# Hybrid layer: causal attention beside gated convolution, then squared-ReLU MLP

A Trainium2 kernel in Tile, and a series of changes to it. Each change is traced through the code, then its result is given.

The kernel normalises 512 rows of `x`, projects them into a gated 31-tap convolution branch and eight attention heads, mixes both through `w_out`, and adds a squared-ReLU MLP and a final norm. Every matrix product is three float32r matmuls over high and low halves (`mm3`, written out in `scores`), with weight units loaded into four `raw` slots and, except for four resident units, split into three `wh` and three `wl` slots. The attention phase is a list of events sorted by `place`; under `tc.manual_schedule()` each engine receives its instructions in that order. PSUM tiles take eight one-bank slots, and convolution taps are drained from the `bgq` queues while matmuls run. Data dependencies and slot releases are synchronised by the framework, so a tile's first write into a reused slot waits until the older tile in that slot has had its last use.

## The inputs

The reference program's inputs, by name, type and shape:

~~~text
x: float32 [1, 512, 1024]
g_mix_norm: float32 [1, 1024]
w_in: float32 [1, 1024, 2560]
b_glu: float32 [1, 1024]
w_dw: float32 [1, 31, 1, 512]
b_dw: float32 [1, 512]
g_conv_ln: float32 [1, 512]
b_conv_ln: float32 [1, 512]
w_out: float32 [1, 1024, 1024]
g_mlp_norm: float32 [1, 1024]
w_mlp_in: float32 [1, 1024, 4096]
w_mlp_out: float32 [1, 4096, 1024]
g_final: float32 [1024]
~~~

## The kernel

This version passes the check below.

~~~python
from collections import deque
from contextlib import ExitStack
import numpy as np
import concourse.bass as bass
import concourse.tile as tile
from concourse import mybir
from concourse._compat import with_exitstack
F32 = mybir.dt.float32
FR = mybir.dt.float32r
AF = mybir.ActivationFunctionType
OP = mybir.AluOpType
AX = mybir.AxisListType
P = 128
D = 1024
S = 512
NT = S // P
KD = D // P
AW = 512
CW = 512
NH = 8
HD = 64
HALF = 8
DFF = 4096
TAPS = 31
EPS = 1e-6
MASKED = -(2.0 ** 127)
POOL_BLOCKS = (0, 2)
CHUNK = 8
LAG = 3
PSTEP = 384
PCOLS = 1664
WARM = 24
C_BG = 0
C_BDW = 8
C_GLN = 12
C_BLN = 16
C_WDW = 20
C_COS = C_WDW + 4 * TAPS
C_SIN = C_COS + NT * HALF
C_G = C_SIN + NT * HALF
C_END = C_G + KD
@with_exitstack
def hybrid_layer(ctx: ExitStack, tc: tile.TileContext, x, pack, w_in, w_out, g_mlp, w1, w2, g_fin, out):
    nc = tc.nc
    perm = ctx.enter_context(tc.tile_pool(name="perm", bufs=1))
    psum = ctx.enter_context(tc.tile_pool(name="psum", bufs=8, space=bass.MemoryType.PSUM))
    ctx.enter_context(tc.manual_schedule())
    def acc(name):
        return psum.tile([P, 512], F32, tag="ps", name=name)
    def bank(name):
        return psum.tile([P, 512], F32, tag="ps", name=name)
    def f32(ap):
        return ap.bitcast(F32)
    def stat(name):
        return perm.tile([P, 1], F32, tag="st", name=name, bufs=32)
    def colblock(w, c):
        return w[:, c * P:(c + 1) * P].rearrange("(a p) b -> p a b", p=P)
    def rowpair(w, k, c0):
        return w[k * P:(k + 2) * P, c0:c0 + 512].rearrange("(a p) b -> p a b", p=P)
    srcs = []
    for i in range(4):
        srcs += [colblock(w_in, 16 + i), colblock(w_in, 12 + i)]
    for w in range(3):
        srcs += [rowpair(w_in, k, w * AW) for k in range(0, KD, 2)]
    for k0 in (0, 4):
        for hf in range(2):
            srcs += [rowpair(w_out, k, hf * 512) for k in (k0, k0 + 2)]
    for c in range(DFF // P // CHUNK):
        srcs += [colblock(w1, c * CHUNK + b) for b in range(CHUNK)]
        for hf in range(2):
            srcs += [rowpair(w2, c * CHUNK + k, hf * 512) for k in range(0, CHUNK, 2)]
    raws, parts = {}, {}
    RAW, SPL = 4, 3
    def load_unit():
        n = len(raws)
        if n < len(srcs):
            raw = perm.tile([P, 1024], F32, tag="raw", name=f"raw{n}", bufs=RAW)
            nc.sync.dma_start(raw.rearrange("p (a b) -> p a b", a=srcs[n].shape[1]), srcs[n])
            raws[n] = raw
    def split_unit(hi_eng=None):
        n = len(parts)
        if n < len(srcs):
            hi = perm.tile([P, 1024], FR, tag="wh", name=f"wh{n}", bufs=SPL)
            lo = perm.tile([P, 1024], FR, tag="wl", name=f"wl{n}", bufs=SPL)
            if hi_eng is nc.vector:
                nc.vector.tensor_copy(hi, raws[n])
            else:
                nc.scalar.copy(hi, raws[n])
            nc.vector.tensor_sub(lo, raws[n], f32(hi))
            a = srcs[n].shape[1]
            parts[n] = (hi.rearrange("p (a b) -> p a b", a=a), lo.rearrange("p (a b) -> p a b", a=a))
            load_unit()
    def resident_unit(hi, lo):
        n = len(parts)
        raw = raws[n].rearrange("p (a b) -> p a b", a=srcs[n].shape[1])
        nc.scalar.copy(hi, raw)
        nc.vector.tensor_sub(lo, raw, f32(hi))
        parts[n] = None
        nunit[0] += 1
        load_unit()
    nunit = [0]
    def unit(ahead=2):
        n = nunit[0]
        nunit[0] += 1
        while len(parts) < min(n + 1 + ahead, len(srcs)):
            split_unit()
        return parts[n]
    bgq = {"dve": deque(), "pool": deque()}
    credit = {"dve": 0.0, "pool": 0.0}
    share = {"dve": 0.6, "pool": 0.97}
    def background(us):
        for e, q in bgq.items():
            credit[e] += us * share[e]
            while q and credit[e] >= q[0][0]:
                cost, fn = q.popleft()
                credit[e] -= cost
                fn()
            if not q:
                credit[e] = min(credit[e], 0.0)
    def mm3(ps, sh, sl, mh, ml, first, last):
        nc.tensor.matmul(ps, sh, mh, start=first, stop=False)
        nc.tensor.matmul(ps, sh, ml, start=False, stop=False)
        nc.tensor.matmul(ps, sl, mh, start=False, stop=last)
        background(3 * mh.shape[-1] / 2400)
    xt = [perm.tile([P, D], F32, tag="x", name=f"x{t}", bufs=NT) for t in range(NT)]
    pk = perm.tile([P, C_END], F32, name="pk")
    for t in range(2):
        nc.sync.dma_start(xt[t], x[t * P:(t + 1) * P, :])
    nc.sync.dma_start(pk, pack)
    load_unit()
    load_unit()
    for t in range(2, NT):
        nc.sync.dma_start(xt[t], x[t * P:(t + 1) * P, :])
    load_unit()
    load_unit()
    mhalf = perm.tile([P, 1], F32, name="mhalf")
    nc.gpsimd.memset(mhalf, -0.5)
    ident = perm.tile([P, P], F32, name="ident")
    nc.gpsimd.memset(ident, 1.0)
    nc.gpsimd.affine_select(ident, ident, pattern=[[-1, P]], base=0, channel_multiplier=1,
                            compare_op=OP.is_equal, fill=0.0)
    warm = bank("warm")
    for _ in range(WARM):
        nc.tensor.transpose(warm[:, 0:P], ident, ident)
    identr = perm.tile([P, P], FR, name="identr")
    nc.vector.tensor_copy(identr, ident)
    maskf = perm.tile([P, P], F32, name="maskf")
    nc.gpsimd.memset(maskf, 0.0)
    nc.gpsimd.affine_select(maskf, maskf, pattern=[[-1, P]], base=0, channel_multiplier=1,
                            compare_op=OP.is_ge, fill=MASKED)
    maskr = perm.tile([P, P], FR, name="maskr")
    nc.vector.tensor_copy(maskr, maskf)
    def rsqrt_of(ssq, scale, add, name):
        ms = stat(f"ms_{name}")
        nc.gpsimd.tensor_scalar(ms, ssq, scale, add, op0=OP.mult, op1=OP.add)
        r = stat(f"r_{name}")
        nc.gpsimd.tensor_tensor(r, ms, mhalf, op=OP.pow)
        return r
    phA = ExitStack()
    pa = phA.enter_context(tc.tile_pool(name="pa", bufs=1))
    xh = perm.tile([P, KD, S], FR, tag="xh", name="xh")
    xl = perm.tile([P, KD, S], FR, tag="xl", name="xl")
    def norm1(t):
        xn = pa.tile([P, D], F32, tag="ptah", name=f"xn{t}", bufs=2)
        ssq = stat(f"ssq{t}")
        nc.scalar.activation(xn, xt[t], AF.Square, accum_out=ssq)
        r = rsqrt_of(ssq, 1.0 / D, EPS, f"n1{t}")
        nc.vector.tensor_scalar(xn, xt[t], r, None, op0=OP.mult)
        return xn
    KORD = (0, 2, 4, 6, 1, 3, 5, 7)
    def transpose_half(xns, hf):
        banks = [acc(f"tx{hf}{b}") for b in range(4)]
        for s in range(2):
            for c in KORD:
                nc.tensor.transpose(banks[c // 2][:, (c % 2) * 256 + s * P:(c % 2) * 256 + (s + 1) * P],
                                    xns[s][:, c * P:(c + 1) * P], ident)
        for c in KORD:
            tp = banks[c // 2][:, (c % 2) * 256:(c % 2 + 1) * 256]
            g = pk[:, C_G + c:C_G + c + 1]
            h, l = xh[:, c, hf * 256:(hf + 1) * 256], xl[:, c, hf * 256:(hf + 1) * 256]
            nc.scalar.activation(h, tp, AF.Copy, scale=g)
            nc.vector.scalar_tensor_tensor(l, tp, g, f32(h), op0=OP.mult, op1=OP.subtract)
    def block(ps, w, mh, ml, cols=slice(0, S)):
        for n, k in enumerate(KORD):
            mm3(ps[:, cols], w[0][:, k], w[1][:, k], mh[:, k, cols], ml[:, k, cols], n == 0, n == KD - 1)
    H0, H1 = slice(0, S // 2), slice(S // 2, S)
    xns = [norm1(0), norm1(1)]
    split_unit()
    transpose_half(xns, 0)
    split_unit()
    xns = [norm1(2), norm1(3)]
    hins, accs = {}, {}
    def wtap(i, j):
        c = C_WDW + i * TAPS + j
        return pk[:, c:c + 1]
    def conv_dve(i, j):
        if j == 0:
            nc.vector.tensor_scalar(accs[i], hins[i][:, 0:S], wtap(i, 0), pk[:, C_BDW + i:C_BDW + i + 1],
                                    op0=OP.mult, op1=OP.add)
        else:
            nc.vector.scalar_tensor_tensor(accs[i], hins[i][:, j:j + S], wtap(i, j), accs[i],
                                           op0=OP.mult, op1=OP.add)
    def conv_pool(i, j):
        if j == 0:
            nc.gpsimd.tensor_scalar(accs[i], hins[i][:, 0:S], wtap(i, 0), pk[:, C_BDW + i:C_BDW + i + 1],
                                    op0=OP.mult, op1=OP.add)
        else:
            tmp = pa.tile([P, S], F32, tag="ctmp", name=f"ct{i}_{j}", bufs=3)
            nc.scalar.activation(tmp, hins[i][:, j:j + S], AF.Copy, scale=wtap(i, j))
            nc.gpsimd.tensor_tensor(accs[i], accs[i], tmp, op=OP.add)
    def glu(i, zg, za):
        sg = pa.tile([P, S], F32, tag="sg", name=f"sg{i}", bufs=1)
        nc.scalar.activation(sg, zg, AF.Sigmoid, bias=pk[:, C_BG + 4 + i:C_BG + 5 + i])
        hin = pa.tile([P, TAPS - 1 + S], F32, tag="hin", name=f"hin{i}", bufs=4)
        nc.gpsimd.memset(hin[:, 0:TAPS - 1], 0.0)
        nc.vector.scalar_tensor_tensor(hin[:, TAPS - 1:], za, pk[:, C_BG + i:C_BG + i + 1], sg,
                                       op0=OP.add, op1=OP.mult)
        hins[i] = hin
        accs[i] = pa.tile([P, S], F32, tag="acc", name=f"acc{i}", bufs=4)
        e, fn, cost = ("pool", conv_pool, 1.33) if i in POOL_BLOCKS else ("dve", conv_dve, 0.67)
        for j in range(TAPS):
            bgq[e].append((cost, lambda i=i, j=j: fn(i, j)))
    z = [bank(f"u{n}") for n in range(3)]
    w = [unit(0), unit(1)]
    block(z[0], w[0], xh, xl, H0)
    block(z[1], w[1], xh, xl, H0)
    transpose_half(xns, 1)
    w.append(unit(0))
    block(z[2], w[2], xh, xl, H0)
    for n in range(3):
        block(z[n], w[n], xh, xl, H1)
        if n == 1:
            glu(0, z[0], z[1])
            split_unit()
    for n in range(3, 8):
        zn = bank(f"u{n}")
        block(zn, unit(), xh, xl)
        z.append(zn)
        if n % 2:
            glu(n // 2, z[n - 1], z[n])
    qTh = pa.tile([P, 4, S], FR, name="qTh")
    qTl = pa.tile([P, 4, S], FR, name="qTl")
    kTh = pa.tile([P, 4, S], FR, name="kTh")
    kTl = pa.tile([P, 4, S], FR, name="kTl")
    vh = pa.tile([P, NT, AW], FR, name="vh")
    vl = pa.tile([P, NT, AW], FR, name="vl")
    def kmajor(banks, mh, ml, k, w, kk, first, last):
        for t in range(NT):
            ts = slice(t * P, (t + 1) * P)
            mm3(banks[t], mh[:, k, ts], ml[:, k, ts], w[0][:, kk], w[1][:, kk], first, last)
    def rope(nm, t, ps):
        qf = pa.tile([P, AW], F32, tag="pr", name=f"{nm}f{t}", bufs=LAG + 1)
        nc.scalar.activation(qf, ps, AF.Copy, scale=HD ** -0.5 if nm == "q" else 1.0)
        qv = qf.rearrange("p (h d) -> p h d", h=NH)
        cos = pk[:, C_COS + t * HALF:C_COS + (t + 1) * HALF].unsqueeze(1).to_broadcast([P, NH, HALF])
        sin = pk[:, C_SIN + t * HALF:C_SIN + (t + 1) * HALF].unsqueeze(1).to_broadcast([P, NH, HALF])
        rt = pa.tile([P, 4, NH, HALF], F32, tag="rope", name=f"rp{nm}{t}", bufs=1)
        x1, x2 = qv[:, :, 0:HALF], qv[:, :, HALF:2 * HALF]
        nc.vector.tensor_tensor(rt[:, 0], x1, cos, op=OP.mult)
        nc.vector.tensor_tensor(rt[:, 1], x2, sin, op=OP.mult)
        nc.vector.tensor_tensor(rt[:, 2], x2, cos, op=OP.mult)
        nc.vector.tensor_tensor(rt[:, 3], x1, sin, op=OP.mult)
        nc.vector.tensor_tensor(x1, rt[:, 0], rt[:, 1], op=OP.subtract)
        nc.vector.tensor_tensor(x2, rt[:, 2], rt[:, 3], op=OP.add)
        return qf
    def rope_transpose(nm, t, qf):
        tp = bank(f"tp{nm}{t}")
        for p in range(4):
            nc.tensor.transpose(tp[:, p * P:(p + 1) * P], qf[:, p * P:(p + 1) * P], ident)
        h, l = (qTh, qTl) if nm == "q" else (kTh, kTl)
        tv = tp.rearrange("p (a b) -> p a b", a=4)
        hs, ls = h[:, :, t * P:(t + 1) * P], l[:, :, t * P:(t + 1) * P]
        nc.scalar.copy(hs, tv)
        nc.vector.tensor_sub(ls, tv, f32(hs))
    def project(nm, late):
        banks = [acc(f"{nm}{t}") for t in range(NT)]
        for kp in range(0, KD, 2):
            w = unit()
            for kk in range(2):
                kmajor(banks, xh, xl, kp + kk, w, kk, kp + kk == 0, kp + kk == KD - 1)
                if late:
                    late.popleft()()
        return banks
    def roped(nm, banks):
        qfs = [rope(nm, t, banks[t]) for t in range(NT)]
        return deque(lambda t=t: rope_transpose(nm, t, qfs[t]) for t in range(NT))
    share["dve"] = 0.7
    qb = project("q", deque())
    share["dve"] = 0.42
    kb = project("k", roped("q", qb))
    late = roped("k", kb)
    share["dve"] = 0.2
    vb = [acc(f"v{t}") for t in range(NT)]
    for kp in range(0, KD, 2):
        w = unit(1) if kp < 2 else None
        for kk in range(2):
            k = kp + kk
            if kp < 2:
                kmajor(vb, xh, xl, k, w, kk, k == 0, False)
                late.popleft()()
                late.popleft()()
    slots = [(h, qt) for h in range(NH) for qt in range(NT)]
    scored, probs, pT, tps = {}, {}, {}, {}
    def scores(h, qt):
        p, r0 = h // 2, (h % 2) * HD
        rows = slice(r0, r0 + HD)
        n = (qt + 1) * P
        qs = slice(qt * P, (qt + 1) * P)
        sp = bank(f"s{h}{qt}")
        qh, ql = qTh[rows, p, qs], qTl[rows, p, qs]
        kh, kl = kTh[rows, p, 0:n], kTl[rows, p, 0:n]
        nc.tensor.matmul(sp[:, 0:n], qh, kh, start=True, stop=False)
        nc.tensor.matmul(sp[:, 0:n], qh, kl, start=False, stop=False)
        nc.tensor.matmul(sp[:, 0:n], ql, kh, start=False, stop=False)
        nc.tensor.matmul(sp[:, qs], identr, maskr, start=False, stop=True)
        nm = stat(f"nm{h}{qt}")
        scored[h, qt] = sp, nm
    def row_max(h, qt):
        n = (qt + 1) * P
        sp, nm = scored[h, qt]
        nc.vector.tensor_reduce(nm, sp[:, 0:n], AX.X, OP.max, negate=True)
    def exponentials(h, qt):
        n = (qt + 1) * P
        sp, nm = scored.pop((h, qt))
        pr = pa.tile([P, S], F32, tag="pr", name=f"pr{h}{qt}", bufs=LAG + 1)
        sm = stat(f"sm{h}{qt}")
        nc.scalar.activation(pr[:, 0:n], sp[:, 0:n], AF.Exp, bias=nm, accum_out=sm)
        probs[h, qt] = pr, sm
    def normalise(h, qt):
        n = (qt + 1) * P
        pr, sm = probs[h, qt]
        rs = stat(f"rs{h}{qt}")
        nc.vector.reciprocal(rs, sm)
        nc.gpsimd.tensor_scalar(pr[:, 0:n], pr[:, 0:n], rs, 1.0, op0=OP.mult, op1=OP.mult)
    def prob_transpose(h, qt):
        pr, _ = probs.pop((h, qt))
        tp = bank(f"pt{h}{qt}")
        for j in range(qt + 1):
            nc.tensor.transpose(tp[:, j * P:(j + 1) * P], pr[:, j * P:(j + 1) * P], ident)
        tps[h, qt] = tp
    def key_tiles(pt, qt):
        back = 256 if qt == 3 else 0
        c0 = qt * P - back
        v = pt[:, c0:c0 + PSTEP * (qt + 1)].rearrange("p (a b) -> p a b", b=PSTEP)
        return v[:, :, back:back + P]
    def prob_high(h, qt):
        tp = tps[h, qt]
        if qt == 0:
            pT[h] = [pa.tile([P, PCOLS], FR, tag="ptah", name=f"ph{h}", bufs=2),
                     pa.tile([P, PCOLS], FR, tag="ptal", name=f"pl{h}", bufs=2)]
        nc.scalar.copy(key_tiles(pT[h][0], qt), tp[:, 0:(qt + 1) * P].rearrange("p (a b) -> p a b", b=P))
    def prob_low(h, qt):
        ph, pl = pT[h]
        tv = tps.pop((h, qt))[:, 0:(qt + 1) * P].rearrange("p (a b) -> p a b", b=P)
        nc.vector.tensor_sub(key_tiles(pl, qt), tv, f32(key_tiles(ph, qt)))
    mix, outs = {}, {}
    def values(h):
        p = h // 2
        ph, pl = pT.pop(h)
        op = bank(f"o{h}")
        outs[h] = op
        cs = slice(p * P, (p + 1) * P)
        for j in range(NT):
            q0 = j * P
            seen = slice(PSTEP * j + q0, PSTEP * j + S)
            mm3(op[:, q0:], vh[:, j, cs], vl[:, j, cs], ph[:, seen], pl[:, seen], j == 0, j == NT - 1)
    def mix_high(h):
        rows = slice((h % 2) * HD, (h % 2 + 1) * HD)
        nc.scalar.copy(mix["h"][rows, h // 2], outs[h][rows])
    def mix_low(h):
        p, rows = h // 2, slice((h % 2) * HD, (h % 2 + 1) * HD)
        op = outs.pop(h)
        nc.vector.tensor_sub(mix["l"][rows, p], op[rows], f32(mix["h"][rows, p]))
    ys = {}
    cps, cbs, lnr, yT = {}, {}, {}, {}
    def ln_transpose(t):
        cps[t] = acc(f"cp{t}")
        for i in range(4):
            nc.tensor.transpose(cps[t][:, i * P:(i + 1) * P], accs[i][:, t * P:(t + 1) * P], ident)
    def ln_stats(t):
        st = perm.tile([P, 6], F32, tag="bn", name=f"bn{t}", bufs=2)
        nc.vector.bn_stats(st, cps[t])
        mv = perm.tile([P, 2], F32, tag="mv", name=f"mv{t}", bufs=2)
        nc.vector.bn_aggr(mv, st)
        lnr[t] = mv, rsqrt_of(mv[:, 1:2], 1.0, EPS, f"ln{t}")
    def ln_scale(t):
        mv, r = lnr.pop(t)
        ys[t] = pa.tile([P, CW], F32, tag="hin", name=f"y{t}", bufs=4)
        nc.vector.tensor_scalar(ys[t], cps.pop(t), mv[:, 0:1], r, op0=OP.subtract, op1=OP.mult)
    def ln_back(i):
        cbs[i] = bank(f"cb{i}")
        for t in range(NT):
            nc.tensor.transpose(cbs[i][:, t * P:(t + 1) * P], ys[t][:, i * P:(i + 1) * P], ident)
    def ln_store(i):
        yT[i] = pa.tile([P, S], F32, tag="acc", name=f"yT{i}", bufs=4)
        nc.scalar.copy(yT[i], cbs.pop(i))
    def swish(i):
        nc.scalar.activation(yT[i], yT[i], AF.Silu, bias=pk[:, C_BLN + i:C_BLN + i + 1],
                             scale=pk[:, C_GLN + i:C_GLN + i + 1])
        nc.vector.tensor_copy(mix["h"][:, 4 + i], yT[i])
        nc.vector.tensor_sub(mix["l"][:, 4 + i], yT[i], f32(mix["h"][:, 4 + i]))
    events = []
    def at(place, fn, *args):
        events.append((place, len(events), fn, args))
    U = {}
    def take(n):
        U[n] = unit(0)
    def vmm(k, t):
        w, ts = U[17 + (k - 2) // 2], slice(t * P, (t + 1) * P)
        mm3(vb[t], xh[:, k, ts], xl[:, k, ts], w[0][:, k % 2], w[1][:, k % 2], False, k == KD - 1)
    def v_store(t):
        nc.scalar.copy(vh[:, t], vb[t])
        nc.vector.tensor_sub(vl[:, t], vb[t], f32(vh[:, t]))
    def mix_tiles():
        mix["h"] = perm.tile([P, KD, S], FR, tag="xh", name="mixh")
        mix["l"] = perm.tile([P, KD, S], FR, tag="xl", name="mixl")
    y0, y1 = {}, {}
    def omm(y, t, k, w, kk):
        if t not in y:
            y[t] = acc(f"y0{t}") if y is y0 else bank(f"y1{t}")
        ts = slice(t * P, (t + 1) * P)
        mm3(y[t], mix["h"][:, k, ts], mix["l"][:, k, ts], U[w][0][:, kk], U[w][1][:, kk], k == 0, False)
    def tap(e):
        if bgq[e]:
            bgq[e].popleft()[1]()
    NS = len(slots)
    for i, s in enumerate(slots):
        at(i, scores, *s)
        at(i + 0.2, row_max, *s)
        at(i + 0.6, exponentials, *s)
        at(i + 1.25, normalise, *s)
        at(i + LAG + 0.15, prob_transpose, *s)
        at(i + LAG + 0.4, prob_high, *s)
        at(i + LAG + 0.55, prob_low, *s)
    at(0, take, 17)
    at(0.7, split_unit)
    at(0.7, take, 18)
    at(3.2, split_unit)
    at(3.2, take, 19)
    for j in range(24):
        at(0.3 + j / 3, vmm, 2 + j // 4, j % 4)
    share["dve"] = share["pool"] = 0.0
    for i in range(10):
        at(i + 0.7, tap, "dve")
        at(i + 0.3, tap, "pool")
    at(7.9, mix_tiles)
    for t in range(NT):
        at(8.1 + 0.4 * t, v_store, t)
    for n, place in ((20, 5.7), (21, 18.7), (22, 22.7), (23, 30.6)):
        at(place, split_unit)
        at(place, take, n)
    for j in range(4):
        at(10.4 + 1.5 * j, ln_transpose, j)
        at(10.7 + 1.5 * j, ln_stats, j)
        at(11.5 + 1.5 * j, ln_scale, j)
        at(18.3 + j, ln_back, j)
        at(18.8 + j, ln_store, j)
    for h in range(NH):
        p = max(10.2, 4 * h + 8.3)
        at(p, values, h)
        at(p + 0.9, mix_high, h)
        at(p + 1.1, mix_low, h)
    for k in range(3):
        for j, d in enumerate((0.4, 1.7, 3.4)):
            at(8 * k + 14 + d, omm, y0, j, k, 20 + k // 2, k % 2)
    for k, place in enumerate((28.6, 29.4, 33.5)):
        at(place, omm, y0, 3, k, 20 + k // 2, k % 2)
    for t, place in enumerate((34.5, 35.5, 37, 38)):
        for k in range(3):
            at(place + 0.2 * k, omm, y1, t, k, 22 + k // 2, k % 2)
    for i in range(4):
        at(34.5 + i / 2, swish, i)
    for t in range(NT):
        at(39 + t / 4, omm, y0, t, 3, 21, 1)
        at(40 + t / 4, omm, y1, t, 3, 23, 1)
    events.sort(key=lambda e: e[:2])
    for _, _, fn, args in events:
        fn(*args)
    phA.close()
    pm = ctx.enter_context(tc.tile_pool(name="pm", bufs=1, reuse_waits="tile"))
    gml = perm.tile([P, D], F32, tag="gbc", name="gmlpbc", bufs=1)
    nc.scalar.dma_start(gml, bass.AP(tensor=g_mlp.tensor, offset=g_mlp.offset, ap=[[0, P], [1, D]]))
    c0 = {}
    def half_ssq(t, name):
        hn = pm.tile([P, D], F32, tag="ostage", name=f"{name}{t}", bufs=2)
        ssq = stat(f"ssq0{name}{t}")
        nc.scalar.activation(hn[:, 0:512], xt[t][:, 0:512], AF.Square, accum_out=ssq)
        c0[t] = stat(f"c0{name}{t}")
        nc.gpsimd.tensor_scalar(c0[t], ssq, 1.0 / D, EPS, op0=OP.mult, op1=OP.add)
    def norm(t, g, name, meanwhile=None, done=None):
        hn = pm.tile([P, D], F32, tag="ostage", name=f"{name}n{t}", bufs=2)
        ssq = stat(f"ssq1{name}{t}")
        nc.scalar.activation(hn[:, 512:], xt[t][:, 512:], AF.Square, accum_out=ssq)
        r = rsqrt_of(ssq, 1.0 / D, c0[t], f"{name}{t}")
        if meanwhile:
            meanwhile()
        for hf in range(2):
            cols = slice(hf * 512, (hf + 1) * 512)
            nc.vector.scalar_tensor_tensor(hn[:, cols], xt[t][:, cols], r, g[:, cols], op0=OP.mult, op1=OP.mult)
            if done:
                done(hn, t, cols)
        return hn
    ff = {}
    def ff_tiles(c):
        ff["h"] = pm.tile([P, CHUNK, S], FR, tag="ffh", name=f"ffh{c}")
        ff["l"] = pm.tile([P, CHUNK, S], FR, tag="ffl", name=f"ffl{c}")
    hTh = pm.tile([P, KD, S], FR, name="hTh")
    hTl = pm.tile([P, KD, S], FR, name="hTl")
    ff_tiles("w")
    for n in range(0, CHUNK, 2):
        resident_unit(ff["h"][:, n:n + 2], ff["l"][:, n:n + 2])
    def transpose_tile(t, src):
        tps = [acc(f"th{t}{b}") for b in range(2)]
        for c in range(KD):
            nc.tensor.transpose(tps[c // 4][:, (c % 4) * P:(c % 4 + 1) * P], src[:, c * P:(c + 1) * P], ident)
        return tps
    def store_tile(t, tps):
        for b, tp in enumerate(tps):
            h = hTh[:, 4 * b:4 * b + 4, t * P:(t + 1) * P]
            l = hTl[:, 4 * b:4 * b + 4, t * P:(t + 1) * P]
            tv = tp.rearrange("p (a b) -> p a b", a=4)
            nc.scalar.copy(h, tv)
            nc.vector.tensor_sub(l, tv, f32(h))
    hns = []
    for t in range(NT):
        for hf, ps in ((0, y0[t]), (1, y1[t])):
            cols = slice(hf * 512, (hf + 1) * 512)
            for k in range(4, KD):
                j = hf * 4 + k - 4
                ts = slice(t * P, (t + 1) * P)
                mm3(ps, mix["h"][:, k, ts], mix["l"][:, k, ts], ff["h"][:, j], ff["l"][:, j], False, k == KD - 1)
                if t and hf == 1 and k == 6:
                    th = transpose_tile(t - 1, hns[t - 1])
            if hf == 0 and t < 3:
                split_unit()
            nc.vector.tensor_add(xt[t][:, cols], xt[t][:, cols], ps)
            if hf == 0:
                half_ssq(t, "h")
        if t:
            hns.append(norm(t, gml, "h", lambda: store_tile(t - 1, th)))
        else:
            hns.append(norm(t, gml, "h"))
    NCH = DFF // P // CHUNK
    def relu_square(c, b, ps):
        rl = pm.tile([P, S], F32, tag="rl", name=f"rl{c}_{b}", bufs=2)
        nc.scalar.activation(rl, ps, AF.Relu)
        sq = pm.tile([P, S], F32, tag="sq", name=f"sq{c}_{b}", bufs=2)
        nc.vector.tensor_mul(sq, rl, rl)
        nc.scalar.copy(ff["h"][:, b], sq)
        nc.vector.tensor_sub(ff["l"][:, b], sq, f32(ff["h"][:, b]))
    def store(ot, t, cols):
        nc.sync.dma_start(out[t * P:(t + 1) * P, cols], ot[:, cols])
    gfi = None
    for c in range(NCH):
        ff_tiles(c)
        b0 = 0
        if c == 0:
            w = [unit(0) for n in range(3)]
            z = [bank(f"ff0_{n}") for n in range(3)]
            for n in range(3):
                block(z[n], w[n], hTh, hTl, H0)
                if n == 1:
                    store_tile(3, transpose_tile(3, hns[3]))
            for n in range(3):
                block(z[n], w[n], hTh, hTl, H1)
                relu_square(c, n, z[n])
                if n < 2:
                    split_unit()
            b0 = 3
            gfi = perm.tile([P, D], F32, tag="gbc", name="gfinbc", bufs=1)
            nc.scalar.dma_start(gfi, bass.AP(tensor=g_fin.tensor, offset=g_fin.offset, ap=[[0, P], [1, D]]))
        for b in range(b0, CHUNK):
            ps = bank(f"ff{c}_{b}")
            block(ps, unit(), hTh, hTl)
            relu_square(c, b, ps)
        def zmm(ps, k, t, w, first, last):
            ts = slice(t * P, (t + 1) * P)
            mm3(ps, ff["h"][:, k, ts], ff["l"][:, k, ts], w[0][:, k % 2], w[1][:, k % 2], first, last)
        for hf in range(2):
            cols = slice(hf * 512, (hf + 1) * 512)
            banks = [acc(f"z{c}{hf}{t}") for t in range(NT)]
            final = c == NCH - 1 and hf == 1
            tail = CHUNK - 4 if final else CHUNK
            for kp in range(0, tail, 2):
                w = unit()
                for k in (kp, kp + 1):
                    for t in range(NT):
                        zmm(banks[t], k, t, w, k == 0, k == CHUNK - 1)
            if not final:
                for t in range(NT):
                    nc.vector.tensor_add(xt[t][:, cols], xt[t][:, cols], banks[t])
                    if c == NCH - 1:
                        half_ssq(t, "f")
                continue
            w = [unit(0), unit(1)]
            for t in range(NT):
                for k in range(tail, CHUNK):
                    zmm(banks[t], k, t, w[(k - tail) // 2], False, k == CHUNK - 1)
                nc.vector.tensor_add(xt[t][:, cols], xt[t][:, cols], banks[t])
                norm(t, gfi, "f", done=store)
def _rope_tables():
    inv = np.float32(500000.0) ** (-np.arange(HALF, dtype=np.float32) * np.float32(2.0) / np.float32(2 * HALF))
    ang = np.arange(S, dtype=np.float32)[:, None] * inv.astype(np.float32)[None, :]
    return np.cos(ang).astype(np.float32), np.sin(ang).astype(np.float32)
def kernel(x, g_mix_norm, w_in, b_glu, w_dw, b_dw, g_conv_ln, b_conv_ln, w_out, g_mlp_norm, w_mlp_in,
           w_mlp_out, g_final):
    import concourse.bacc as bacc
    from concourse.bass_utils import run_bass_kernel_spmd
    def arr(a):
        return np.ascontiguousarray(np.asarray(a))
    pack = np.empty((P, C_END), np.float32)
    pack[:, C_BG:C_BG + 8] = arr(b_glu).reshape(8, P).T
    pack[:, C_BDW:C_BDW + 4] = arr(b_dw).reshape(4, P).T
    pack[:, C_GLN:C_GLN + 4] = arr(g_conv_ln).reshape(4, P).T
    pack[:, C_BLN:C_BLN + 4] = arr(b_conv_ln).reshape(4, P).T
    pack[:, C_WDW:C_COS] = arr(w_dw).reshape(TAPS, 4, P).transpose(2, 1, 0).reshape(P, 4 * TAPS)
    cos, sin = _rope_tables()
    pack[:, C_COS:C_SIN] = cos.reshape(NT, P, HALF).transpose(1, 0, 2).reshape(P, NT * HALF)
    pack[:, C_SIN:C_G] = sin.reshape(NT, P, HALF).transpose(1, 0, 2).reshape(P, NT * HALF)
    pack[:, C_G:C_END] = arr(g_mix_norm).reshape(KD, P).T
    arrays = {
        "x": arr(x).reshape(S, D),
        "pack": pack,
        "w_in": arr(w_in).reshape(D, -1),
        "w_out": arr(w_out).reshape(D, D),
        "g_mlp": arr(g_mlp_norm).reshape(1, D),
        "w1": arr(w_mlp_in).reshape(D, DFF),
        "w2": arr(w_mlp_out).reshape(DFF, D),
        "g_fin": arr(g_final).reshape(1, D),
    }
    nc = bacc.Bacc("TRN2", target_bir_lowering=False, num_devices=1)
    args = [nc.dram_tensor(n, a.shape, F32, kind="ExternalInput").ap() for n, a in arrays.items()]
    args.append(nc.dram_tensor("out", (S, D), F32, kind="ExternalOutput").ap())
    with tile.TileContext(nc) as tc:
        hybrid_layer(tc, *args)
    r = run_bass_kernel_spmd(nc, [arrays], core_ids=[0])
    return r.results[0]["out"].reshape(1, S, D)
~~~

## The check

Each version is built for the chip and then run in the instruction-level simulator with its race detector on. The run must end, and the outputs must be finite and agree with the reference within bounds. A version can fail by a data race (a PSUM bank conflict among them), a semaphore race, a deadlock, NaN or inf, wrong values, a read of memory that it has not written, or a refusal by the build. The simulator fills memory that was never written with NaN and refuses most reads of bytes that still belong to an earlier tile. Tile gives a tile its slot at its first write; tiles of one tag take their slots in the order in which the code first writes them, while other ready work may be reordered; a deadlock over slots is found when the kernel is built.

## Change 1, to the kernel above

~~~diff
--- before.py
+++ after.py
@@ -43,10 +43,10 @@
 def hybrid_layer(ctx: ExitStack, tc: tile.TileContext, x, pack, w_in, w_out, g_mlp, w1, w2, g_fin, out):
     nc = tc.nc
     perm = ctx.enter_context(tc.tile_pool(name="perm", bufs=1))
-    psum = ctx.enter_context(tc.tile_pool(name="psum", bufs=8, space=bass.MemoryType.PSUM))
+    psum = ctx.enter_context(tc.tile_pool(name="psum", bufs=4, space=bass.MemoryType.PSUM))
     ctx.enter_context(tc.manual_schedule())
     def acc(name):
-        return psum.tile([P, 512], F32, tag="ps", name=name)
+        return psum.tile([P, 512], F32, tag="acc", name=name)
     def bank(name):
         return psum.tile([P, 512], F32, tag="ps", name=name)
     def f32(ap):
@@ -450,11 +450,11 @@
         at(place, split_unit)
         at(place, take, n)
     for j in range(4):
-        at(10.4 + 1.5 * j, ln_transpose, j)
-        at(10.7 + 1.5 * j, ln_stats, j)
-        at(11.5 + 1.5 * j, ln_scale, j)
-        at(18.3 + j, ln_back, j)
-        at(18.8 + j, ln_store, j)
+        at(9.8 + j, ln_transpose, j)
+        at(10.1 + j, ln_stats, j)
+        at(11 + j, ln_scale, j)
+        at(14.3 + j, ln_back, j)
+        at(14.8 + j, ln_store, j)
     for h in range(NH):
         p = max(10.2, 4 * h + 8.3)
         at(p, values, h)
@@ -487,13 +487,11 @@
         nc.scalar.activation(hn[:, 0:512], xt[t][:, 0:512], AF.Square, accum_out=ssq)
         c0[t] = stat(f"c0{name}{t}")
         nc.gpsimd.tensor_scalar(c0[t], ssq, 1.0 / D, EPS, op0=OP.mult, op1=OP.add)
-    def norm(t, g, name, meanwhile=None, done=None):
+    def norm(t, g, name, done=None):
         hn = pm.tile([P, D], F32, tag="ostage", name=f"{name}n{t}", bufs=2)
         ssq = stat(f"ssq1{name}{t}")
         nc.scalar.activation(hn[:, 512:], xt[t][:, 512:], AF.Square, accum_out=ssq)
         r = rsqrt_of(ssq, 1.0 / D, c0[t], f"{name}{t}")
-        if meanwhile:
-            meanwhile()
         for hf in range(2):
             cols = slice(hf * 512, (hf + 1) * 512)
             nc.vector.scalar_tensor_tensor(hn[:, cols], xt[t][:, cols], r, g[:, cols], op0=OP.mult, op1=OP.mult)
@@ -510,12 +508,11 @@
     for n in range(0, CHUNK, 2):
         resident_unit(ff["h"][:, n:n + 2], ff["l"][:, n:n + 2])
     def transpose_tile(t, src):
-        tps = [acc(f"th{t}{b}") for b in range(2)]
-        for c in range(KD):
-            nc.tensor.transpose(tps[c // 4][:, (c % 4) * P:(c % 4 + 1) * P], src[:, c * P:(c + 1) * P], ident)
-        return tps
-    def store_tile(t, tps):
-        for b, tp in enumerate(tps):
+        for b in range(2):
+            tp = acc(f"th{t}{b}")
+            for j in range(4):
+                c = 4 * b + j
+                nc.tensor.transpose(tp[:, j * P:(j + 1) * P], src[:, c * P:(c + 1) * P], ident)
             h = hTh[:, 4 * b:4 * b + 4, t * P:(t + 1) * P]
             l = hTl[:, 4 * b:4 * b + 4, t * P:(t + 1) * P]
             tv = tp.rearrange("p (a b) -> p a b", a=4)
@@ -536,10 +533,7 @@
             nc.vector.tensor_add(xt[t][:, cols], xt[t][:, cols], ps)
             if hf == 0:
                 half_ssq(t, "h")
-        if t:
-            hns.append(norm(t, gml, "h", lambda: store_tile(t - 1, th)))
-        else:
-            hns.append(norm(t, gml, "h"))
+        hns.append(norm(t, gml, "h"))
     NCH = DFF // P // CHUNK
     def relu_square(c, b, ps):
         rl = pm.tile([P, S], F32, tag="rl", name=f"rl{c}_{b}", bufs=2)
@@ -559,8 +553,7 @@
             z = [bank(f"ff0_{n}") for n in range(3)]
             for n in range(3):
                 block(z[n], w[n], hTh, hTl, H0)
-                if n == 1:
-                    store_tile(3, transpose_tile(3, hns[3]))
+            transpose_tile(3, hns[3])
             for n in range(3):
                 block(z[n], w[n], hTh, hTl, H1)
                 relu_square(c, n, z[n])
@@ -597,7 +590,7 @@
                 for k in range(tail, CHUNK):
                     zmm(banks[t], k, t, w[(k - tail) // 2], False, k == CHUNK - 1)
                 nc.vector.tensor_add(xt[t][:, cols], xt[t][:, cols], banks[t])
-                norm(t, gfi, "f", done=store)
+                norm(t, gfi, "f", store)
 def _rope_tables():
     inv = np.float32(500000.0) ** (-np.arange(HALF, dtype=np.float32) * np.float32(2.0) / np.float32(2 * HALF))
     ang = np.arange(S, dtype=np.float32)[:, None] * inv.astype(np.float32)[None, :]
~~~

The change gives `acc` its own four-slot PSUM tag beside a four-slot `ps`, brings the `ln_*` events forward, and folds `store_tile` into `transpose_tile`. Two things are to be checked: whether each `acc` slot passing from `vb` to `cps` to `y0` is released before its next first write must proceed, and whether `hTh` and `hTl` hold tile 3 before the `H1` blocks read them.

The last `vmm` stands at place 7.97, and `v_store` reads `vb` at 8.1, 8.5, 8.9 and 9.3. `ln_transpose` first writes `cps` at 9.8, 10.8, 11.8 and 12.8, and `ln_scale` reads them last at 11 to 14. `y0` tiles open at 14.4, 15.7, 17.4 and 28.6. Every release stands earlier in the code than the write that needs it, so no wait closes a circle. The `ps` tag never passes four: score, `pt`, `o2` and `cbs[2]` at 16.3, and `y1[0]` to `y1[2]` with `o7` at 37. The taps are complete too: 54 of 62 leave each queue before the events, and eight `tap` calls finish by 7.7.

`H0` covers tiles 0 and 1, `H1` tiles 2 and 3. `transpose_tile(2, ...)` runs at `t` = 3. `transpose_tile(3, hns[3])` stands between the two loops and now contains `nc.scalar.copy(h, tv)` and `nc.vector.tensor_sub(l, tv, f32(h))`, so columns 384 to 511 are written before `H1` reads them. `norm(t, gfi, "f", store)` binds `store` to the fourth parameter, `done`.

Verdict: it passes the check.

Result: the version passed the check.

## Change 2, on top of change 1

~~~diff
--- before.py
+++ after.py
@@ -43,10 +43,10 @@
 def hybrid_layer(ctx: ExitStack, tc: tile.TileContext, x, pack, w_in, w_out, g_mlp, w1, w2, g_fin, out):
     nc = tc.nc
     perm = ctx.enter_context(tc.tile_pool(name="perm", bufs=1))
-    psum = ctx.enter_context(tc.tile_pool(name="psum", bufs=4, space=bass.MemoryType.PSUM))
+    psum = ctx.enter_context(tc.tile_pool(name="psum", bufs=8, space=bass.MemoryType.PSUM))
     ctx.enter_context(tc.manual_schedule())
     def acc(name):
-        return psum.tile([P, 512], F32, tag="acc", name=name)
+        return psum.tile([P, 512], F32, tag="ps", name=name)
     def bank(name):
         return psum.tile([P, 512], F32, tag="ps", name=name)
     def f32(ap):
@@ -446,25 +446,23 @@
     at(7.9, mix_tiles)
     for t in range(NT):
         at(8.1 + 0.4 * t, v_store, t)
-    for n, place in ((20, 5.7), (21, 18.7), (22, 22.7), (23, 30.6)):
+    for n, place in ((20, 5.7), (21, 18.7), (22, 22.7), (23, 30.5)):
         at(place, split_unit)
         at(place, take, n)
     for j in range(4):
-        at(9.8 + j, ln_transpose, j)
-        at(10.1 + j, ln_stats, j)
-        at(11 + j, ln_scale, j)
-        at(14.3 + j, ln_back, j)
-        at(14.8 + j, ln_store, j)
+        at(10.4 + 1.5 * j, ln_transpose, j)
+        at(10.7 + 1.5 * j, ln_stats, j)
+        at(11.5 + 1.5 * j, ln_scale, j)
+        at(18.3 + j, ln_back, j)
+        at(18.8 + j, ln_store, j)
     for h in range(NH):
         p = max(10.2, 4 * h + 8.3)
         at(p, values, h)
         at(p + 0.9, mix_high, h)
         at(p + 1.1, mix_low, h)
     for k in range(3):
-        for j, d in enumerate((0.4, 1.7, 3.4)):
+        for j, d in enumerate((0.4, 1.4, 2.7, 3.4)):
             at(8 * k + 14 + d, omm, y0, j, k, 20 + k // 2, k % 2)
-    for k, place in enumerate((28.6, 29.4, 33.5)):
-        at(place, omm, y0, 3, k, 20 + k // 2, k % 2)
     for t, place in enumerate((34.5, 35.5, 37, 38)):
         for k in range(3):
             at(place + 0.2 * k, omm, y1, t, k, 22 + k // 2, k % 2)
@@ -527,7 +525,7 @@
                 ts = slice(t * P, (t + 1) * P)
                 mm3(ps, mix["h"][:, k, ts], mix["l"][:, k, ts], ff["h"][:, j], ff["l"][:, j], False, k == KD - 1)
                 if t and hf == 1 and k == 6:
-                    th = transpose_tile(t - 1, hns[t - 1])
+                    transpose_tile(t - 1, hns[t - 1])
             if hf == 0 and t < 3:
                 split_unit()
             nc.vector.tensor_add(xt[t][:, cols], xt[t][:, cols], ps)
~~~

The change returns all PSUM tiles to one eight-slot tag, delays the `ln_*` events, and spreads the `omm` calls for `y0[3]` across the slots like the other three. Two things are to be checked: whether eight `ps` slots suffice while `y0` stays open beside score, `pt`, `o`, `cbs` and `y1` tiles, and whether `U[20]` has its last read before unit 23 takes its `wh` and `wl` slots.

`y0` tiles open at 14.4, 15.4, 16.7 and 17.4 and stay live past the events. A score tile lives from x.0 to x.6, a `pt` from x.15 to x.55, an `o` for 1.1 places, a `cbs` for 0.5. At 20.3 the live tiles are four `y0`, score, `pt`, `o3` and `cbs[2]`: eight. At 21.3 `o3` still awaits `mix_low` at 21.4, and with `cbs[3]` the count is eight again. At 37 there are four `y0`, `y1[0]`, `y1[1]`, `o7` and `y1[2]`; `o7` ends at 37.4, before `y1[3]` at 38. Earlier, `vb` with score and `pt` makes six. No ninth tile is needed, and each reused slot is released by earlier code.

`U[20]` serves `k` = 0 and 1. The `k` = 1 calls stand at 22.4, 23.4, 24.7 and 25.4. Units 17 to 19 are last read by 7.97, so units 20, 21 and 22 fill the three slots by 22.7. Unit 23 is split at 30.5, after 25.4, so unit 20's slots are free for it.

Verdict: it passes the check.

Result: the version passed the check.

## Change 3, on top of change 2

~~~diff
--- before.py
+++ after.py
@@ -461,8 +461,10 @@
         at(p + 0.9, mix_high, h)
         at(p + 1.1, mix_low, h)
     for k in range(3):
-        for j, d in enumerate((0.4, 1.4, 2.7, 3.4)):
+        for j, d in enumerate((0.4, 1.7, 3.4)):
             at(8 * k + 14 + d, omm, y0, j, k, 20 + k // 2, k % 2)
+    for k in range(3):
+        at(33.5 + k / 2, omm, y0, 3, k, 20 + k // 2, k % 2)
     for t, place in enumerate((34.5, 35.5, 37, 38)):
         for k in range(3):
             at(place + 0.2 * k, omm, y1, t, k, 22 + k // 2, k % 2)
~~~

The change moves the first three `omm` calls for `y0[3]` to places 33.5 through 34.5 and shifts those of `y0[1]` and `y0[2]` slightly. Two things are to be checked: whether the reads of `U[20]` for `y0[3]` can complete without waiting on unit 23, which reuses its `wh` and `wl` slots, and whether `y0[3]` can take a `ps` slot among the `o` and `y1` tiles.

`U[20]` is read for `y0[3]` at places 33.5 and 34, while unit 23 is split at 30.5. The three `wh` slots then hold units 20, 21 and 22; unit 21 is read until 39.75 and unit 22 from 34.5. So `nc.scalar.copy(hi, raws[n])` for unit 23 waits for unit 20, and the `tensor_sub` into `lo` waits on VectorE for `hi`. The page "PSUM — Partial Sum Buffer" states that ScalarE and VectorE queues are strict FIFO, and `tc.manual_schedule()` keeps code order. `prob_low(6, 3)` at 30.55, `exponentials(7, 2)` at 30.6 and everything later on both engines stand behind.

TensorE goes on until `ps` is full: `y0[0]` to `y0[2]`, `scores(7, 2)`, `scores(7, 3)`, and the `pt` tiles of (6, 3), (7, 0) and (7, 1) make eight. `values(6)` at 32.3 needs a ninth slot. The five attention tiles need the blocked engines, and the three `y0` need matmuls at 39 and later.

`y0[3]` at 33.5 stands behind `values(6)`. It alone can release unit 20, which the blocked split awaits: the circle is closed.

Verdict: it deadlocks.

Result: the version deadlocked.

~~~text
DeadlockException: Deadlock detected!
Tile raw27_2121 (needed by I-2122, InstDMACopy from kernel.py::78) is waiting for a slot of tag 'raw' of pool 'perm' (bufs=4); all of that tag's slots are held by raw23_1301, raw24_1390, raw25_1805, raw26_1928.
Tile wh23_2117 (needed by I-2119, InstTensorCopy from kernel.py::88) is waiting for a slot of tag 'wh' of pool 'perm' (bufs=3); all of that tag's slots are held by wh20_1386, wh21_1801, wh22_1924.
Tile o6_2155 (needed by I-2156, InstMatmult from kernel.py::121) is waiting for a slot of tag 'ps' of pool 'psum' (bufs=8); all of that tag's slots are held by pt63_2104, pt70_2133, pt71_2149, s72_2098, s73_2127, y00_1672, y01_1714, y02_1767.
If the tiles on a line above must be live at the same time, raise bufs= for their tag or give some of them another tag.
[cut]
~~~

## Change 4, on top of change 2

~~~diff
--- before.py
+++ after.py
@@ -43,10 +43,10 @@
 def hybrid_layer(ctx: ExitStack, tc: tile.TileContext, x, pack, w_in, w_out, g_mlp, w1, w2, g_fin, out):
     nc = tc.nc
     perm = ctx.enter_context(tc.tile_pool(name="perm", bufs=1))
-    psum = ctx.enter_context(tc.tile_pool(name="psum", bufs=8, space=bass.MemoryType.PSUM))
+    psum = ctx.enter_context(tc.tile_pool(name="psum", bufs=4, space=bass.MemoryType.PSUM))
     ctx.enter_context(tc.manual_schedule())
     def acc(name):
-        return psum.tile([P, 512], F32, tag="ps", name=name)
+        return psum.tile([P, 512], F32, tag="acc", name=name)
     def bank(name):
         return psum.tile([P, 512], F32, tag="ps", name=name)
     def f32(ap):
@@ -107,7 +107,7 @@
         return parts[n]
     bgq = {"dve": deque(), "pool": deque()}
     credit = {"dve": 0.0, "pool": 0.0}
-    share = {"dve": 0.6, "pool": 0.97}
+    share = {"dve": 0.6, "pool": 1.0}
     def background(us):
         for e, q in bgq.items():
             credit[e] += us * share[e]
@@ -217,7 +217,7 @@
                                        op0=OP.add, op1=OP.mult)
         hins[i] = hin
         accs[i] = pa.tile([P, S], F32, tag="acc", name=f"acc{i}", bufs=4)
-        e, fn, cost = ("pool", conv_pool, 1.33) if i in POOL_BLOCKS else ("dve", conv_dve, 0.67)
+        e, fn, cost = ("pool", conv_pool, 1.36) if i in POOL_BLOCKS else ("dve", conv_dve, 0.67)
         for j in range(TAPS):
             bgq[e].append((cost, lambda i=i, j=j: fn(i, j)))
     z = [bank(f"u{n}") for n in range(3)]
@@ -284,12 +284,9 @@
     def roped(nm, banks):
         qfs = [rope(nm, t, banks[t]) for t in range(NT)]
         return deque(lambda t=t: rope_transpose(nm, t, qfs[t]) for t in range(NT))
-    share["dve"] = 0.7
     qb = project("q", deque())
-    share["dve"] = 0.42
     kb = project("k", roped("q", qb))
     late = roped("k", kb)
-    share["dve"] = 0.2
     vb = [acc(f"v{t}") for t in range(NT)]
     for kp in range(0, KD, 2):
         w = unit(1) if kp < 2 else None
@@ -374,7 +371,7 @@
     ys = {}
     cps, cbs, lnr, yT = {}, {}, {}, {}
     def ln_transpose(t):
-        cps[t] = acc(f"cp{t}")
+        cps[t] = bank(f"cp{t}")
         for i in range(4):
             nc.tensor.transpose(cps[t][:, i * P:(i + 1) * P], accs[i][:, t * P:(t + 1) * P], ident)
     def ln_stats(t):
@@ -420,9 +417,9 @@
             y[t] = acc(f"y0{t}") if y is y0 else bank(f"y1{t}")
         ts = slice(t * P, (t + 1) * P)
         mm3(y[t], mix["h"][:, k, ts], mix["l"][:, k, ts], U[w][0][:, kk], U[w][1][:, kk], k == 0, False)
-    def tap(e):
-        if bgq[e]:
-            bgq[e].popleft()[1]()
+    def rest_of_convolution():
+        while bgq["dve"] or bgq["pool"]:
+            background(1.0)
     NS = len(slots)
     for i, s in enumerate(slots):
         at(i, scores, *s)
@@ -439,22 +436,19 @@
     at(3.2, take, 19)
     for j in range(24):
         at(0.3 + j / 3, vmm, 2 + j // 4, j % 4)
-    share["dve"] = share["pool"] = 0.0
-    for i in range(10):
-        at(i + 0.7, tap, "dve")
-        at(i + 0.3, tap, "pool")
+    at(4, rest_of_convolution)
     at(7.9, mix_tiles)
     for t in range(NT):
         at(8.1 + 0.4 * t, v_store, t)
-    for n, place in ((20, 5.7), (21, 18.7), (22, 22.7), (23, 30.5)):
+    for n, place in ((20, 5.7), (21, 8.7), (22, 10.7), (23, 29.5)):
         at(place, split_unit)
         at(place, take, n)
     for j in range(4):
-        at(10.4 + 1.5 * j, ln_transpose, j)
-        at(10.7 + 1.5 * j, ln_stats, j)
-        at(11.5 + 1.5 * j, ln_scale, j)
-        at(18.3 + j, ln_back, j)
-        at(18.8 + j, ln_store, j)
+        at(8.4 + j, ln_transpose, j)
+        at(8.7 + j, ln_stats, j)
+        at(9.6 + j, ln_scale, j)
+        at(13.4 + j, ln_back, j)
+        at(13.9 + j, ln_store, j)
     for h in range(NH):
         p = max(10.2, 4 * h + 8.3)
         at(p, values, h)
~~~

The change splits PSUM into four-slot `acc` and `ps`, puts `cps` in `ps`, finishes the convolution in `rest_of_convolution`, and brings the `ln_*` events and units 21 to 23 forward. Two things are to be checked: whether four `ps` slots can serve `cps` beside score, `pt` and `o` tiles without a circular wait, and whether units 21 to 23 reuse only `wh` and `wl` slots whose reads can finish.

`cps` tiles live 8.4 to 9.6, 9.4 to 10.6, 10.4 to 11.6 and 11.4 to 12.6. At 9.4 score, `pt`, `cps[0]` and `cps[1]` are four; at 10.2 score, `pt`, `cps[1]` and `o0` are four. At 10.4 `cps[2]` is a fifth and must wait. The `pt` of slot (1, 3) needs only `prob_high` at 10.4 on ScalarE and `prob_low` at 10.55 on VectorE. Neither reads `cps[2]`, whose first reader `ln_stats` stands behind them at 10.7. The slot returns while TensorE waits. `o0` ends at 11.3, so `cps[3]` at 11.4 is the fourth. Places 12.3, 13.4, 16.4 and 37 also reach four and no more.

Units 18 and 19 are last read at 5.3 and 7.97. Unit 21 at 8.7 and unit 22 at 10.7 therefore stand beside unit 20 in three slots. Unit 23 at 29.5 needs unit 20, whose last read is `y0[3]` with `k` = 1 at 8 + 14 + 3.4 = 25.4. Those reads depend on nothing from unit 23, so its slots become free.

Verdict: it passes the check.

Result: the version passed the check.

## Change 5, on top of change 2

~~~diff
--- before.py
+++ after.py
@@ -461,8 +461,10 @@
         at(p + 0.9, mix_high, h)
         at(p + 1.1, mix_low, h)
     for k in range(3):
-        for j, d in enumerate((0.4, 1.4, 2.7, 3.4)):
+        for j, d in enumerate((0.4, 1.7, 3.4)):
             at(8 * k + 14 + d, omm, y0, j, k, 20 + k // 2, k % 2)
+    for k, place in enumerate((28.6, 29.4, 33.5)):
+        at(place, omm, y0, 3, k, 20 + k // 2, k % 2)
     for t, place in enumerate((34.5, 35.5, 37, 38)):
         for k in range(3):
             at(place + 0.2 * k, omm, y1, t, k, 22 + k // 2, k % 2)
@@ -485,7 +487,7 @@
         nc.scalar.activation(hn[:, 0:512], xt[t][:, 0:512], AF.Square, accum_out=ssq)
         c0[t] = stat(f"c0{name}{t}")
         nc.gpsimd.tensor_scalar(c0[t], ssq, 1.0 / D, EPS, op0=OP.mult, op1=OP.add)
-    def norm(t, g, name, done=None):
+    def norm(t, g, name, meanwhile=None, done=None):
         hn = pm.tile([P, D], F32, tag="ostage", name=f"{name}n{t}", bufs=2)
         ssq = stat(f"ssq1{name}{t}")
         nc.scalar.activation(hn[:, 512:], xt[t][:, 512:], AF.Square, accum_out=ssq)
~~~

The change reschedules the `omm` calls for `y0[3]` to 28.6, 29.4 and 33.5 and adds a `meanwhile` parameter to `norm` ahead of `done`. Two things are to be checked: whether the last reads of `U[20]` precede the split of unit 23 into its `wh` and `wl` slots, and whether `store` still reaches `norm` as `done` so that every column of `out` is written.

`U[20]` serves `k` = 0 and 1 of `y0`. Tiles 0 to 2 read it last at 8 + 14 + 3.4 = 25.4, and `y0[3]` reads it at 28.6 and 29.4. Unit 23 is split at 30.5, with units 20, 21 and 22 in the three `wh` and `wl` slots. The last read of unit 20 precedes that split in the code, so its slots are released and this place holds. `y0[3]` opens at 28.6 beside three `y0`, `o5` and at most one score tile, well inside eight `ps` slots.

The signature is now `norm(t, g, name, meanwhile=None, done=None)`. The final loop calls `norm(t, gfi, "f", store)`, with `store` as the fourth positional argument, so it binds to `meanwhile`. The body has no use of `meanwhile`, and `done` stays `None`, so `if done:` is false for both halves of all four tiles.

`store` holds the only `dma_start` whose destination is `out`. It is never called, so none of the 512 × 1024 elements is written and all keep the simulator's NaN fill. A chip would not deliver the result either.

Verdict: it produces NaN or inf.

Result: the version produced NaN or inf.

~~~text
output 0 (1, 512, 1024): relative error nan (under 2e-2 is asked for); farthest at (0, 0, 0): nan for -22.903287887573242; 524288 of 524288 elements are not finite
~~~

## Change 6, on top of change 2

~~~diff
--- before.py
+++ after.py
@@ -446,7 +446,7 @@
     at(7.9, mix_tiles)
     for t in range(NT):
         at(8.1 + 0.4 * t, v_store, t)
-    for n, place in ((20, 5.7), (21, 18.7), (22, 22.7), (23, 30.5)):
+    for n, place in ((20, 5.7), (21, 18.7), (22, 22.7), (23, 29.5)):
         at(place, split_unit)
         at(place, take, n)
     for j in range(4):
@@ -461,8 +461,10 @@
         at(p + 0.9, mix_high, h)
         at(p + 1.1, mix_low, h)
     for k in range(3):
-        for j, d in enumerate((0.4, 1.4, 2.7, 3.4)):
+        for j, d in enumerate((0.4, 1.7, 3.4)):
             at(8 * k + 14 + d, omm, y0, j, k, 20 + k // 2, k % 2)
+    for k in range(3):
+        at(33.5 + k / 2, omm, y0, 3, k, 20 + k // 2, k % 2)
     for t, place in enumerate((34.5, 35.5, 37, 38)):
         for k in range(3):
             at(place + 0.2 * k, omm, y1, t, k, 22 + k // 2, k % 2)
~~~

The change takes unit 23 at place 29.5 and moves the first three `omm` calls for `y0[3]` to places 33.5 through 34.5. Two things are to be checked: whether `y0[3]` can take its `ps` slot in code order among the `o` and `y1` tiles, and whether the reads of `U[20]` can complete without depending on unit 23, which reuses its `wh` and `wl` slots.

`y0[3]` is first written at place 33.5, behind every earlier first write of `ps`. `y0[0]` to `y0[2]` hold three of the eight slots until after their matmuls at 39 and later. From 29 on, code order asks for `scores(7, 1)` at 29, the `pt` of (6, 2) at 29.15, `scores(7, 2)` at 30, the `pt` of (6, 3) at 30.15 and `scores(7, 3)` at 31. That makes eight, and `prob_transpose(7, 0)` at 31.15 needs a release.

Unit 23 is split at 29.5 while units 20, 21 and 22 hold the three `wh` slots. Its `nc.scalar.copy(hi, raws[n])` waits for unit 20, and the `tensor_sub` into `lo` waits on VectorE for `hi`. By the page "PSUM — Partial Sum Buffer" both queues are strict FIFO, and `tc.manual_schedule()` keeps code order, so `prob_low(6, 2)` at 29.55 and `exponentials(7, 1)` at 29.6 stand behind. None of the five attention tiles can be released.

Unit 20 awaits `y0[3]` at 33.5 and 34. Those matmuls stand behind `prob_transpose(7, 0)`, which awaits the engines that unit 23 blocks: a circle.

Verdict: it deadlocks.

Result: the version deadlocked.

~~~text
DeadlockException: Deadlock detected!
Tile raw27_2098 (needed by I-2099, InstDMACopy from kernel.py::78) is waiting for a slot of tag 'raw' of pool 'perm' (bufs=4); all of that tag's slots are held by raw23_1301, raw24_1390, raw25_1805, raw26_1928.
Tile wh23_2094 (needed by I-2096, InstTensorCopy from kernel.py::88) is waiting for a slot of tag 'wh' of pool 'perm' (bufs=3); all of that tag's slots are held by wh20_1386, wh21_1801, wh22_1924.
Tile pt70_2133 (needed by I-2134, InstMatmult from kernel.py::339) is waiting for a slot of tag 'ps' of pool 'psum' (bufs=8); all of that tag's slots are held by pt62_2083, pt63_2110, s71_2077, s72_2104, s73_2127, y00_1672, y01_1714, y02_1767.
If the tiles on a line above must be live at the same time, raise bufs= for their tag or give some of them another tag.
[cut]
~~~

## Change 7, on top of change 2

~~~diff
--- before.py
+++ after.py
@@ -43,10 +43,10 @@
 def hybrid_layer(ctx: ExitStack, tc: tile.TileContext, x, pack, w_in, w_out, g_mlp, w1, w2, g_fin, out):
     nc = tc.nc
     perm = ctx.enter_context(tc.tile_pool(name="perm", bufs=1))
-    psum = ctx.enter_context(tc.tile_pool(name="psum", bufs=8, space=bass.MemoryType.PSUM))
+    psum = ctx.enter_context(tc.tile_pool(name="psum", bufs=4, space=bass.MemoryType.PSUM))
     ctx.enter_context(tc.manual_schedule())
     def acc(name):
-        return psum.tile([P, 512], F32, tag="ps", name=name)
+        return psum.tile([P, 512], F32, tag="acc", name=name)
     def bank(name):
         return psum.tile([P, 512], F32, tag="ps", name=name)
     def f32(ap):
@@ -107,7 +107,7 @@
         return parts[n]
     bgq = {"dve": deque(), "pool": deque()}
     credit = {"dve": 0.0, "pool": 0.0}
-    share = {"dve": 0.6, "pool": 0.97}
+    share = {"dve": 0.6, "pool": 1.0}
     def background(us):
         for e, q in bgq.items():
             credit[e] += us * share[e]
@@ -217,7 +217,7 @@
                                        op0=OP.add, op1=OP.mult)
         hins[i] = hin
         accs[i] = pa.tile([P, S], F32, tag="acc", name=f"acc{i}", bufs=4)
-        e, fn, cost = ("pool", conv_pool, 1.33) if i in POOL_BLOCKS else ("dve", conv_dve, 0.67)
+        e, fn, cost = ("pool", conv_pool, 1.36) if i in POOL_BLOCKS else ("dve", conv_dve, 0.67)
         for j in range(TAPS):
             bgq[e].append((cost, lambda i=i, j=j: fn(i, j)))
     z = [bank(f"u{n}") for n in range(3)]
@@ -284,12 +284,9 @@
     def roped(nm, banks):
         qfs = [rope(nm, t, banks[t]) for t in range(NT)]
         return deque(lambda t=t: rope_transpose(nm, t, qfs[t]) for t in range(NT))
-    share["dve"] = 0.7
     qb = project("q", deque())
-    share["dve"] = 0.42
     kb = project("k", roped("q", qb))
     late = roped("k", kb)
-    share["dve"] = 0.2
     vb = [acc(f"v{t}") for t in range(NT)]
     for kp in range(0, KD, 2):
         w = unit(1) if kp < 2 else None
@@ -374,7 +371,7 @@
     ys = {}
     cps, cbs, lnr, yT = {}, {}, {}, {}
     def ln_transpose(t):
-        cps[t] = acc(f"cp{t}")
+        cps[t] = bank(f"cp{t}")
         for i in range(4):
             nc.tensor.transpose(cps[t][:, i * P:(i + 1) * P], accs[i][:, t * P:(t + 1) * P], ident)
     def ln_stats(t):
@@ -446,15 +443,15 @@
     at(7.9, mix_tiles)
     for t in range(NT):
         at(8.1 + 0.4 * t, v_store, t)
-    for n, place in ((20, 5.7), (21, 18.7), (22, 22.7), (23, 30.5)):
+    for n, place in ((20, 5.7), (21, 8.7), (22, 10.7), (23, 29.5)):
         at(place, split_unit)
         at(place, take, n)
     for j in range(4):
-        at(10.4 + 1.5 * j, ln_transpose, j)
-        at(10.7 + 1.5 * j, ln_stats, j)
-        at(11.5 + 1.5 * j, ln_scale, j)
-        at(18.3 + j, ln_back, j)
-        at(18.8 + j, ln_store, j)
+        at(8.4 + j, ln_transpose, j)
+        at(8.7 + j, ln_stats, j)
+        at(9.6 + j, ln_scale, j)
+        at(13.4 + j, ln_back, j)
+        at(13.9 + j, ln_store, j)
     for h in range(NH):
         p = max(10.2, 4 * h + 8.3)
         at(p, values, h)
~~~

The change splits PSUM into four-slot `acc` and `ps`, puts `cps` in `ps`, alters the background shares and pool cost, and brings the `ln_*` events and units 21 to 23 forward. Two things are to be checked: whether the `tap` events have emptied both `bgq` queues before `ln_transpose` reads `accs`, and whether four `ps` slots can carry `cps` beside score, `pt` and `o` tiles without a circular wait.

Each queue receives 62 taps. From `glu(0)` to the events the matmuls give Pool 74.24 of credit at share 1.0; at 1.36 a tap, 54 leave and 8 remain. From `glu(1)` on VectorE gets 66.56 × 0.6 = 39.94; at 0.67 a tap, 59 leave and 3 remain. Ten `tap` events stand for each queue. Pool's eighth is at 7.3 and VectorE's third at 2.7, so both queues are empty before `ln_transpose` at 8.4.

With four `ps` slots, place 9.4 holds score, `pt`, `cps[0]` and `cps[1]`. Place 10.2 holds score, `pt`, `cps[1]` and `o0`. `cps[2]` at 10.4 is a fifth and waits. `prob_high(1, 3)` at 10.4 on ScalarE and `prob_low(1, 3)` at 10.55 on VectorE finish the `pt` without reading `cps[2]`; its first reader, `ln_stats`, comes at 10.7. The wait therefore ends without a circle. `mix_low(0)` at 11.3 ends `o0` before `cps[3]` at 11.4, which makes four again. Later peaks, at 12.3, 13.4, 16.4 and 37, are four.

Verdict: it passes the check.

Result: the version passed the check.
